# A change to a kernel

A Trainium2 kernel in Tile. Each change is traced through the code before it is run; then its result is given, and at the end why.

## The inputs

From the reference program:

~~~python
D_MODEL = 1024
BATCH = 1
SEQ = 512
DEPTH = 2
N_META = 16
EXPAND = 2
D_INNER = EXPAND * D_MODEL
GLA_HEADS = 4
GLA_DK = D_INNER // 2
GLA_DV = D_INNER
GLA_HK = GLA_DK // GLA_HEADS
GLA_HV = GLA_DV // GLA_HEADS
GLA_RANK = 16
GLA_TAU = 16.0
GLA_CHUNK = 64
GLA_PROJ = 2 * GLA_DK + GLA_DV + D_INNER + GLA_RANK
DIFF_HEAD_DIM = 128
DIFF_HEADS = D_INNER // (2 * DIFF_HEAD_DIM)
DIFF_PROJ = 4 * D_INNER
DIFF_QBLOCK = 128
REL_BUCKETS = 32
REL_MAX_EXACT = 16
REL_MAX_DIST = 128
EPS = 1e-6
N_GLA = (DEPTH + 1) // 2
N_DIFF = DEPTH // 2
kernel_name = "hybrid_gla_diffattn_meta_trunk"
_drawn_inputs = setup_inputs
def setup_inputs(seed: int = 0) -> dict:
    key = jax.random.key(seed)
    ks = jax.random.split(key, 16)
    nrm = jax.random.normal
    f32 = jnp.float32
    return {
        "x": nrm(ks[0], (BATCH, SEQ, D_MODEL), f32),
        "meta": nrm(ks[1], (N_META, D_MODEL), f32),
        "g_norm": 1.0 + 0.02 * nrm(ks[2], (DEPTH, D_MODEL), f32),
        "gla_w_in": nrm(ks[3], (N_GLA, D_MODEL, GLA_PROJ), f32) * D_MODEL ** -0.5,
        "gla_w_gate_up": nrm(ks[4], (N_GLA, GLA_RANK, GLA_DK), f32) * GLA_RANK ** -0.5,
        "gla_b_gate": 0.1 * nrm(ks[5], (N_GLA, GLA_DK), f32),
        "gla_gnorm": 1.0 + 0.02 * nrm(ks[6], (N_GLA, D_INNER), f32),
        "gla_w_out": nrm(ks[7], (N_GLA, D_INNER, D_MODEL), f32) * D_INNER ** -0.5,
        "diff_w_in": nrm(ks[8], (N_DIFF, D_MODEL, DIFF_PROJ), f32) * D_MODEL ** -0.5,
        "diff_lam": 0.1 * nrm(ks[9], (N_DIFF, 4, DIFF_HEAD_DIM), f32),
        "diff_gnorm": 1.0 + 0.02 * nrm(ks[10], (N_DIFF, 2 * DIFF_HEAD_DIM), f32),
        "diff_w_out": nrm(ks[11], (N_DIFF, D_INNER, D_MODEL), f32) * D_INNER ** -0.5,
        "rel_bias": 0.5 * nrm(ks[12], (REL_BUCKETS, DIFF_HEADS), f32),
        "g_final": 1.0 + 0.02 * nrm(ks[13], (D_MODEL,), f32),
    }
def setup_inputs(seed=0):
    import zlib
    import numpy as np
    out = dict(_drawn_inputs(seed))
    spreads = {}
    factors = {'gla_gnorm': 4.768, 'diff_gnorm': 8.0, 'g_final': 2.746}
    for name, (base, spread) in spreads.items():
        noise = np.random.default_rng([zlib.crc32(name.encode()), seed]).standard_normal(out[name].shape)
        drawn = base * np.exp(spread * noise) if base else spread * noise
        out[name] = __import__('jax').numpy.asarray(drawn.astype(out[name].dtype))
    for name, factor in factors.items():
        out[name] = (out[name] * factor).astype(out[name].dtype)
    return out
~~~

## The kernel

This version passes the check below.

~~~python
import math
from collections import deque
from contextlib import ExitStack
import numpy as np
import concourse.bass as bass
import concourse.tile as tile
from concourse import mybir
from concourse._compat import with_exitstack
F32 = mybir.dt.float32
F32R = mybir.dt.float32r
I32 = mybir.dt.int32
AF = mybir.ActivationFunctionType
ALU = mybir.AluOpType
AX = mybir.AxisListType
PSUM = bass.MemoryType.PSUM
P = 128
D = 1024
NM = 16
NR = 512
L = NM + NR
DI = 2048
KT = D // P
HT = L // 2
G_HEADS, G_HK, G_HV = 4, 256, 512
D_HEADS = 8
RANK = 16
EPS = 1e-6
LAM_INIT = 0.8 - 0.6 * math.exp(-0.3)
NEG = -1.0e30
DECAY_LIMIT = -60.0
NBUCK = 32
TLEN = 656
MASKS = ("diag", 1, 2, 4, 8, 16, 32, 64)
def shape_constants():
    ident = np.eye(P, dtype=np.float32)
    j, i = np.arange(P)[:, None], np.arange(P)[None, :]
    tri = (j <= i).astype(np.float32)
    levels = [ident]
    for s in MASKS[1:]:
        same = (j // (2 * s)) == (i // (2 * s))
        levels.append((same & (j % (2 * s) < s) & (i % (2 * s) >= s)).astype(np.float32))
    hot = np.zeros((NBUCK + 1, TLEN), np.float32)
    for t in range(TLEN):
        n = t - (P - 1)
        if n < 0:
            hot[NBUCK, t] = 1.0
        elif n < 16:
            hot[n, t] = 1.0
        else:
            large = 16 + int(math.log(n / 16.0) / math.log(8.0) * 16 + 1e-9)
            hot[min(large, NBUCK - 1), t] = 1.0
    return {"ident": ident, "tri": tri, "levels": np.stack(levels), "hot": hot}
class Weaver:
    def __init__(self):
        self.queue, self.late = deque(), []
    def add(self, gen):
        self.queue.append(gen)
        return gen
    def defer(self, us, fn):
        self.late.append([us, fn])
    def spent(self, us):
        for d in self.late:
            d[0] -= us
        while self.late and self.late[0][0] <= 0:
            self.late.pop(0)[1]()
    def fill(self, us):
        while us > 0 and self.queue:
            try:
                c = next(self.queue[0])
            except StopIteration:
                self.queue.popleft()
                continue
            us -= c
            self.spent(c)
    def finish(self, gen=None):
        while self.queue and (gen is None or gen in self.queue):
            self.fill(0.1)
    def flush(self):
        while self.late:
            self.late.pop(0)[1]()
class Weights:
    def __init__(self, load, split):
        self.load, self.split = load, split
        self.todo, self.raws, self.ready = deque(), deque(), deque()
    def want(self, key, subs):
        for i, sub in enumerate(subs):
            self.todo.append((key if i == 0 else None, sub))
    def ahead(self):
        if self.todo:
            key, sub = self.todo.popleft()
            if key is not None:
                self.raw = self.raws.popleft() if self.raws else self.load(*key)
                nxt = next((k for k, _ in self.todo if k is not None), None)
                if nxt is not None:
                    self.raws.append(self.load(*nxt))
            self.ready.append(self.split(self.raw, *sub))
    def take(self):
        if not self.ready:
            self.ahead()
        w = self.ready.popleft()
        if not self.ready:
            self.ahead()
        return w
@with_exitstack
def trunk(ctx, tc, x, meta, g_norm, gla_w_in, gla_w_gate_up, gla_b_gate, gla_gnorm, gla_w_out,
          diff_w_in, diff_lam, diff_gnorm, diff_w_out, rel_bias, g_final,
          c_ident, c_tri, c_levels, c_hot, out):
    nc = tc.nc
    act, dve, pe, pool, sp = nc.scalar, nc.vector, nc.tensor, nc.gpsimd, nc.sync
    ctx.enter_context(tc.manual_schedule(engines={mybir.EngineType.PE}))
    x = x[0]
    g_w_in, g_w_up, g_b, g_gn, g_w_out = (
        gla_w_in[0], gla_w_gate_up[0], gla_b_gate, gla_gnorm[0], gla_w_out[0])
    d_w_in, d_lam, d_gn, d_w_out = diff_w_in[0], diff_lam[0], diff_gnorm[0], diff_w_out[0]
    cp = ctx.enter_context(tc.tile_pool(name="cp", bufs=1))
    wp = ctx.enter_context(tc.tile_pool(name="wp", bufs=2))
    dp = ctx.enter_context(tc.tile_pool(name="dp", bufs=2, space=bass.MemoryType.DRAM))
    pp_pool = ctx.enter_context(tc.tile_pool(name="pp", bufs=2, space=PSUM))
    ps_pool = ctx.enter_context(tc.tile_pool(name="ps", bufs=4, space=PSUM))
    xp = ctx.enter_context(tc.tile_pool(name="xp", bufs=1))
    kp = ctx.enter_context(tc.tile_pool(name="kp", bufs=1))
    uid = [0]
    def T(p, shape, dt, tag, **kw):
        uid[0] += 1
        return p.tile(shape, dt, tag=tag, name=f"{tag}_{uid[0]}", **kw)
    def pp_tile():
        return T(pp_pool, [P, 2, 512], F32, "pp")
    def ps_tile():
        return T(ps_pool, [P, 512], F32, "ps")
    def h2(t):
        return t.rearrange("p (a b) -> p a b", a=2)
    def split(hi, lo, src, scale=None):
        if scale is None:
            act.activation(hi, src, AF.Copy)
            dve.tensor_tensor(lo, src, hi.bitcast(F32), op=ALU.subtract)
        else:
            act.activation(hi, src, AF.Copy, scale=scale)
            dve.scalar_tensor_tensor(lo, src, scale, hi.bitcast(F32), op0=ALU.mult, op1=ALU.subtract)
    def load_w(w, r0, nk, c0):
        ncol = 2048 // nk
        t = T(wp, [P, nk, ncol], F32, "raw")
        sp.dma_start(t, w[r0:r0 + nk * P, c0:c0 + ncol].rearrange("(k p) c -> p k c", p=P))
        return t
    def split_w(raw, ca):
        nk, ncol = raw.shape[1], raw.shape[2] // 2
        wh = T(wp, [P, nk, ncol], F32R, "wh")
        wl = T(wp, [P, nk, ncol], F32R, "wl")
        split(wh, wl, raw[:, :, ca:ca + ncol])
        return wh, wl
    W = Weaver()
    ws = Weights(load_w, split_w)
    def mm3(ps, a, b, first=True, last=True):
        pairs = ((a[0], b[0]), (a[0], b[1]), (a[1], b[0]))
        for n, (l, r) in enumerate(pairs):
            pe.matmul(ps, l, r, start=first and n == 0, stop=last and n == 2)
    def project(w, xs, n0, nn, banks, ks=range(KT)):
        (wh, wl), (xh, xl) = w, xs
        nk = wh.shape[1]
        for k in ks:
            for n, (a, b) in enumerate(((wh, xh), (wh, xl), (wl, xh))):
                for i, bank in enumerate(banks):
                    pe.matmul(bank, a[:, k, :], b[:, k, n0 + i * nn:n0 + (i + 1) * nn],
                              start=k == 0 and n == 0, stop=k == nk - 1 and n == 2)
            yield 3 * len(banks) * max(nn / 2400.0, 0.107)
    def run(gen):
        for _ in gen:
            pass
    def rstd_of(dst, ss, n, np_=P):
        dve.tensor_scalar(dst, ss, 1.0 / n, EPS, op0=ALU.mult, op1=ALU.add)
        pool.tensor_tensor(dst, dst, mhalf[:np_, :dst.shape[1]], op=ALU.pow)
    BLK = [(0, NM)] + [(NM + P * b, P) for b in range(4)]
    class Head:
        pass
    xh = T(xp, [P, KT, L], F32R, "xh")
    xl = T(xp, [P, KT, L], F32R, "xl")
    xs = (xh, xl)
    b_all = T(kp, [P, KT, L], F32, "keep")
    gctx = ctx.enter_context(ExitStack())
    hp = gctx.enter_context(tc.tile_pool(name="hp", bufs=1))
    hT = T(hp, [P, KT, L], F32, "hT")
    gp = gctx.enter_context(tc.tile_pool(name="gp", bufs=1))
    tp = gctx.enter_context(tc.tile_pool(name="tp", bufs=5))
    def tmp():
        return T(tp, [P, L], F32, "t")
    xt = []
    for b, tag in enumerate(("S", "qs", "ks", "qsh", "qsl")):
        t0, n = BLK[b]
        t = T(gp, [P, D], F32, tag)
        sp.dma_start(t[:n], meta if b == 0 else x[(b - 1) * P:b * P])
        xt.append(t)
    ident = cp.tile([P, P], F32, name="ident")
    sp.dma_start(ident, c_ident)
    g_sb = cp.tile([P, 2, KT], F32, name="g_sb")
    sp.dma_start(g_sb, g_norm.rearrange("l (k p) -> p l k", p=P))
    glr_raw = T(gp, [P, KT, RANK], F32, "z")
    sp.dma_start(glr_raw, g_w_in[:, 6144:6160].rearrange("(k p) c -> p k c", p=P))
    wup = T(gp, [P, D], F32, "S1")
    dve.memset(wup, 0.0)
    for r in (0, 32, 64):
        sp.dma_start(wup[r:r + RANK], g_w_up)
    for r in (16, 80):
        sp.dma_start(wup[r:r + 1], g_b)
    tri = cp.tile([P, P], F32, name="tri")
    sp.dma_start(tri, c_tri)
    gn_sb = cp.tile([P, 16], F32, name="gn_sb")
    sp.dma_start(gn_sb, g_gn.rearrange("(k p) -> p k", p=P))
    dg_sb = cp.tile([P, 2], F32, name="dg_sb")
    sp.dma_start(dg_sb, d_gn.rearrange("(k p) -> p k", p=P))
    ones = cp.tile([P, P], F32, name="ones")
    dve.memset(ones, 1.0)
    one1 = ones[:, 0:1]
    mhalf = cp.tile([P, 8], F32, name="mhalf")
    dve.memset(mhalf, -0.5)
    act.preload_act_table_set("natural_log_exp_and_others")
    def want_cols(w, cols):
        for c in cols:
            ws.want((w, 0, KT, c), [(0,), (P,)])
    xn = []
    for b, (t0, n) in enumerate(BLK):
        sq = pp_tile()
        ss = T(tp, [P, 2], F32, "st")
        act.activation(sq[:n], h2(xt[b][:n]), AF.Square, accum_out=ss[:n, 0:1])
        rstd_of(ss[:n, 1:2], ss[:n, 0:1], D, n)
        halves = [T(gp, [P, 512], F32, f"y{i}", bufs=4) for i in range(2)] if b else [T(gp, [P, D], F32, "S0")]
        for i, t in enumerate(halves):
            w = t.shape[1]
            dve.tensor_scalar(t[:n], xt[b][:n, i * w:(i + 1) * w], ss[:n, 1:2], None, op0=ALU.mult)
        xn.append(halves)
    for b, (t0, n) in enumerate(BLK):
        pt = pp_tile()
        v = pt.rearrange("p a (k c) -> p (a k) c", k=4)
        for k in range(KT):
            pe.transpose(v[:, k, :n], xt[b][:n, k * P:(k + 1) * P], ident[:n, :n])
        act.activation(hT[:, :, t0:t0 + n], v[:, :, :n], AF.Copy)
    pm = ps_tile()
    for k in range(KT):
        pe.transpose(pm[:, k * NM:(k + 1) * NM], xn[0][0][:NM, k * P:(k + 1) * P], ident[:NM, :NM])
    xm = tmp()[:, :KT * NM].rearrange("p (k m) -> p k m", k=KT)
    dve.tensor_tensor(xm, pm[:, :KT * NM].rearrange("p (k m) -> p k m", k=KT),
                      g_sb[:, 0, :].unsqueeze(2).to_broadcast([P, KT, NM]), op=ALU.mult)
    split(xh[:, :, :NM], xl[:, :, :NM], xm)
    for k in range(KT):
        pt = ps_tile()
        for b in range(1, 5):
            pe.transpose(pt[:, (b - 1) * P:b * P], xn[b][k // 4][:, (k % 4) * P:(k % 4 + 1) * P], ident)
        split(xh[:, k, NM:], xl[:, k, NM:], pt, scale=g_sb[:, 0, k:k + 1])
    def proj_full(done, xs=xs):
        w = ws.take()
        pp = pp_tile()
        yield from project(w, xs, 0, HT, [pp[:, 0, :HT], pp[:, 1, :HT]])
        done(pp[:, :, :HT])
    def q_gla_qk(hd, s):
        c = 256 * hd
        want_cols(g_w_in, [c, 1024 + c])
        def gen():
            s.qs = T(gp, [P, 2, L], F32, "qs")
            s.ks = T(gp, [P, 2, L], F32, "ks")
            for dst, sc, sign in ((s.qs, 1.0 / 16.0, 1.0), (s.ks, 1.0, -1.0)):
                for i in range(2):
                    e = tmp()
                    src = b_all[:, 2 * hd + i, :]
                    if sign < 0:
                        dve.tensor_scalar(e, src, DECAY_LIMIT, None, op0=ALU.max)
                        src = e
                    act.activation(e, src, AF.Exp, scale=sign)
                    def done(pp):
                        dve.scalar_tensor_tensor(h2(dst[:, i, :]), pp, sc, h2(e), op0=ALU.mult, op1=ALU.mult)
                    yield from proj_full(done)
        return W.add(gen())
    def to_tokens(vt, blocks):
        pq = pp_tile()
        for b, (t0, n) in enumerate(blocks):
            o = pq[:NM, 1, :P] if b == 0 else pq[:, 0, (b - 1) * P:b * P]
            pe.transpose(o, vt[:, t0:t0 + n], ident)
        return pq[:, 0, :], pq[:NM, 1, :P]
    def q_gla_v(hd, s):
        want_cols(g_w_in, [2048 + 512 * hd, 2048 + 512 * hd + 256])
        def gen():
            s.v = [[T(gp, [P, 512], F32R, f"v{i}", bufs=5) for _ in range(5)] for i in range(2)]
            for m in range(4):
                def done(pp, m=m):
                    vt = tmp()
                    act.activation(h2(vt), pp, AF.Copy)
                    def post():
                        pt, pm = to_tokens(vt, BLK)
                        cs = slice(m * P, (m + 1) * P)
                        split(s.v[0][0][:NM, cs], s.v[1][0][:NM, cs], pm)
                        for b in range(1, 5):
                            split(s.v[0][b][:, cs], s.v[1][b][:, cs], pt[:, (b - 1) * P:b * P])
                    W.defer(1.4, post)
                yield from proj_full(done)
        return W.add(gen())
    def q_gla_z(hd, s):
        want_cols(g_w_in, [4096 + 512 * hd, 4096 + 512 * hd + 256])
        def gen():
            s.z = T(gp, [P, 4, L], F32, "z")
            for m in range(4):
                def done(pp, m=m):
                    e, zg = tmp(), tmp()
                    act.activation(h2(e), pp, AF.Tanh, scale=0.5)
                    act.activation(h2(zg), pp, AF.Copy, scale=gn_sb[:, 4 * hd + m:4 * hd + m + 1])
                    dve.scalar_tensor_tensor(s.z[:, m, :], e, 1.0, zg, op0=ALU.add, op1=ALU.mult)
                yield from proj_full(done)
        return W.add(gen())
    def q_gla_out(hd, s, sink=None):
        for i in range(2):
            ws.want((g_w_out, 512 * hd, 4, 512 * i), [(0,), (256,)])
        def gen():
            for c in range(4):
                wh, wl = ws.take()
                for mm in range(2):
                    m = 2 * c + mm
                    pp = pp_tile()
                    for k in range(4):
                        for n, (a, yy) in enumerate(((wh, s.y[0]), (wh, s.y[1]), (wl, s.y[0]))):
                            for i in range(2):
                                pe.matmul(pp[:, i, :HT], a[:, k, mm * P:(mm + 1) * P], yy[k][:, i * HT:(i + 1) * HT],
                                          start=k == 0 and n == 0, stop=k == 3 and n == 2)
                        yield 0.68
                    dve.tensor_tensor(h2(hT[:, m, :]), h2(hT[:, m, :]), pp[:, :, :HT], op=ALU.add)
                    if sink is not None:
                        sink(m)
        return W.add(gen())
    heads = [Head() for _ in range(G_HEADS)]
    q_gla_v(0, heads[0])
    tri16 = cp.tile([P, P], F32R, name="tri16")
    dve.tensor_scalar(tri16, tri, 1.0 / 16.0, None, op0=ALU.mult)
    ones_r = cp.tile([P, P], F32R, name="ones_r")
    dve.tensor_copy(ones_r, ones)
    glr = [T(gp, [P, KT, 96], F32R, tag) for tag in ("kd", "kdt0")]
    for t in glr:
        dve.memset(t.bitcast(F32), 0.0)
    for c in (0, 32, 64):
        split(glr[0][:, :, c:c + RANK], glr[1][:, :, c:c + RANK], glr_raw)
    pg = pp_tile()
    run(project(glr, xs, 0, HT, [pg[:96, 0, :HT], pg[:96, 1, :HT]]))
    gs = T(gp, [P, L], F32R, "a0")
    gh = T(gp, [P, L], F32R, "a1")
    dve.memset(gs.bitcast(F32), 1.0)
    act.activation(h2(gs[0:RANK]), pg[0:RANK, :, :HT], AF.Copy)
    act.activation(h2(gs[64:64 + RANK]), pg[64:64 + RANK, :, :HT], AF.Copy)
    act.activation(h2(gh[32:32 + RANK]), pg[32:32 + RANK, :, :HT], AF.Copy)
    dve.tensor_tensor(h2(gs[32:32 + RANK]), pg[32:32 + RANK, :, :HT], h2(gh[32:32 + RANK]).bitcast(F32), op=ALU.subtract)
    wur = T(gp, [P, D], F32R, "kdt1")
    act.activation(wur, wup, AF.Copy)
    dve.tensor_tensor(wur[64:96], wup[64:96], wur[64:96].bitcast(F32), op=ALU.subtract)
    W.fill(2.0)
    lgs = {}
    def decay_u(b):
        t0, n = BLK[b]
        e = T(gp, [P, D], F32, ("qs", "ks")[b % 2])
        lh = T(gp, [P, D], F32R, ("qsh", "S")[b % 2])
        ll = T(gp, [P, D], F32R, ("qsl", "S0")[b % 2])
        for i in range(2):
            pu = ps_tile()
            pe.matmul(pu[:n], gs[:, t0:t0 + n], wur[:, 512 * i:512 * (i + 1)], start=True, stop=True)
            ei = e[:n, 512 * i:512 * (i + 1)]
            act.activation(ei, pu[:n], AF.Abs)
            act.activation(ei, ei, AF.Exp, scale=-1.0)
            act.activation(ei, ei, AF.Ln, bias=one1[:n])
            dve.scalar_tensor_tensor(ei, pu[:n], 0.0, ei, op0=ALU.min, op1=ALU.subtract)
        split(lh[:n], ll[:n], e[:n])
        lgs[b] = lh, ll
    def decay_sum(b):
        t0, n = BLK[b]
        lh, ll = lgs.pop(b)
        for i in range(2):
            pb = ps_tile().rearrange("p (k c) -> p k c", k=4)
            for k in range(4):
                cs = slice((4 * i + k) * P, (4 * i + k + 1) * P)
                pe.matmul(pb[:, k, :n], lh[:n, cs], tri16[:n, :n], start=True, stop=False)
                pe.matmul(pb[:, k, :n], ll[:n, cs], tri16[:n, :n], start=False, stop=True)
            dve.tensor_copy(b_all[:, 4 * i:4 * i + 4, t0:t0 + n], pb[:, :, :n])
    decay_u(0)
    for b in range(5):
        W.fill(2.0)
        if b < 4:
            decay_u(b + 1)
        W.fill(2.0)
        decay_sum(b)
    eL = T(hp, [P, KT, 5], F32, "eL")
    act.activation(eL, b_all[:, :, NM - 1::P], AF.Exp)
    fl = T(hp, [P, 2], F32, "fl")
    dve.tensor_scalar(gn_sb, gn_sb, 0.5, None, op0=ALU.mult)
    dve.tensor_reduce(fl[:, 0:1], b_all[:, :, NM - 1::P], axis=AX.XY, op=ALU.min)
    dve.tensor_scalar(fl[:, 1:2], fl[:, 0:1], DECAY_LIMIT, None, op0=ALU.is_lt)
    W.fill(2.0)
    pf = ps_tile()
    pe.matmul(pf[0:1, 0:1], fl[:, 1:2], one1, start=True, stop=True)
    fi = T(hp, [1, 1], I32, "fi")
    dve.tensor_copy(fi, pf[0:1, 0:1])
    def steep_scores(hd, s):
        qk = T(gp, [P, 2, L], F32, "qsh")
        acc = tmp()
        dve.memset(acc, 0.0)
        for i in range(2):
            bt = b_all[:, 2 * hd + i, :]
            for which in range(2):
                c = 1024 * which + 256 * hd + i * P
                raw = T(gp, [P, KT, P], F32, "S")
                sp.dma_start(raw, g_w_in[:, c:c + P].rearrange("(k p) c -> p k c", p=P))
                wt = [T(gp, [P, KT, P], F32R, f"S{j}") for j in range(2)]
                split(wt[0], wt[1], raw)
                pp = pp_tile()
                run(project(wt, xs, 0, HT, [pp[:, 0, :HT], pp[:, 1, :HT]]))
                dve.tensor_scalar(h2(qk[:, which, :]), pp[:, :, :HT], 1.0 / 16.0 if which == 0 else 1.0, None, op0=ALU.mult)
            e = tmp()
            for t0, n in BLK[:4]:
                dve.tensor_tensor(e[:, t0:t0 + n], bt[:, t0:t0 + n],
                                  bt[:, t0 + n - 1:t0 + n].to_broadcast([P, n]), op=ALU.subtract)
            act.activation(e[:, :400], e[:, :400], AF.Exp, scale=-1.0)
            dve.tensor_tensor(s.kd[:, i, :], qk[:, 1, :400], e[:, :400], op=ALU.mult)
            for lv, half in enumerate(MASKS):
                mk = T(tp, [P, P], F32, "mk", bufs=1)
                sp.dma_start(mk, c_levels[lv])
                for t0, n, nb in ((0, NM, 1), (NM, NR, 4)):
                    if half == "diag":
                        qe, ke = qk[:, 0, t0:t0 + n], qk[:, 1, t0:t0 + n]
                    else:
                        if 2 * half > n:
                            continue
                        g = 2 * half
                        e, ket = tmp(), tmp()
                        bv = bt[:, t0:t0 + n].rearrange("p (a g) -> p a g", g=g)
                        dve.tensor_tensor(e[:, :n].rearrange("p (a g) -> p a g", g=g), bv,
                                          bv[:, :, half - 1:half].to_broadcast([P, n // g, g]), op=ALU.subtract)
                        act.activation(e[:, :n], e[:, :n], AF.Abs)
                        act.activation(e[:, :n], e[:, :n], AF.Exp, scale=-1.0)
                        dve.tensor_tensor(ket[:, :n], qk[:, 1, t0:t0 + n], e[:, :n], op=ALU.mult)
                        dve.tensor_tensor(e[:, :n], qk[:, 0, t0:t0 + n], e[:, :n], op=ALU.mult)
                        qe, ke = e[:, :n], ket[:, :n]
                    ps = ps_tile()
                    c = n // nb
                    for b in range(nb):
                        pe.matmul(ps[:c, b * c:(b + 1) * c], ke[:, b * c:(b + 1) * c], qe[:, b * c:(b + 1) * c],
                                  start=True, stop=True)
                    r = tmp()
                    dve.tensor_tensor(r[:c, :n].rearrange("p (b c) -> p b c", b=nb),
                                      ps[:c, :n].rearrange("p (b c) -> p b c", b=nb),
                                      mk[:c, :c].unsqueeze(1).to_broadcast([c, nb, c]), op=ALU.mult)
                    dve.tensor_tensor(acc[:c, t0:t0 + n], acc[:c, t0:t0 + n], r[:c, :n], op=ALU.add)
        split(s.a[0][:, NM:], s.a[1][:, NM:], acc[:, NM:])
        split(s.a[0][:NM, :NM], s.a[1][:NM, :NM], acc[:NM, :NM])
    def gla_scores(hd, s):
        s.a = [T(gp, [P, L], F32R, f"a{i}") for i in range(2)]
        s.kd = T(gp, [P, 2, 400], F32, "kd")
        for i in range(2):
            dve.tensor_scalar(s.kd[:, i, :NM], s.ks[:, i, :NM], eL[:, 2 * hd + i, 0:1], None, op0=ALU.mult)
            dve.tensor_tensor(s.kd[:, i, NM:].rearrange("p (b c) -> p b c", b=3),
                              s.ks[:, i, NM:400].rearrange("p (b c) -> p b c", b=3),
                              eL[:, 2 * hd + i, 1:4].unsqueeze(2).to_broadcast([P, 3, P]), op=ALU.mult)
        for t0, n, nb in ((0, NM, 1), (NM, NR, 4)):
            ps = ps_tile()
            c = n // nb
            for b in range(nb):
                ta = t0 + b * c
                for i in range(2):
                    pe.matmul(ps[:c, b * c:(b + 1) * c], s.ks[:, i, ta:ta + c], s.qs[:, i, ta:ta + c],
                              start=i == 0, stop=i == 1)
            r = tmp()
            dve.tensor_tensor(r[:c, :n].rearrange("p (b c) -> p b c", b=nb),
                              ps[:c, :n].rearrange("p (b c) -> p b c", b=nb),
                              tri[:c, :c].unsqueeze(1).to_broadcast([c, nb, c]), op=ALU.mult)
            split(s.a[0][:c, t0:t0 + n], s.a[1][:c, t0:t0 + n], r[:c, :n])
    def gla_ready(hd, s):
        s.q2 = [T(gp, [P, 2, L], F32R, t) for t in ("qsh", "qsl")]
        for i in range(2):
            split(s.q2[0][:, i, :], s.q2[1][:, i, :], s.qs[:, i, :])
        s.k2 = [T(gp, [P, 4, 256], F32R, f"kdt{i}") for i in range(2)]
        for i in range(2):
            pt, pm = ps_tile(), ps_tile()
            for b, (t0, n) in enumerate(BLK[:4]):
                o = pm[:NM, :P] if b == 0 else pt[:, (b - 1) * P:b * P]
                pe.transpose(o, s.kd[:, i, t0:t0 + n], ident)
            split(s.k2[0][:NM, 0, i * P:(i + 1) * P], s.k2[1][:NM, 0, i * P:(i + 1) * P], pm[:NM, :P])
            split(s.k2[0][:, 1:4, i * P:(i + 1) * P], s.k2[1][:, 1:4, i * P:(i + 1) * P],
                  pt[:, :384].rearrange("p (b c) -> p b c", b=3))
    def gla_blocks(hd, s, fill):
        s.y = [[T(gp, [P, L], F32R, f"y{i}", bufs=4) for _ in range(4)] for i in range(2)]
        S = T(gp, [P, 2, 512], F32, "S")
        def update(b):
            t0, n = BLK[b]
            for i in range(2):
                pS = ps_tile()
                mm3(pS, [s.k2[j][:n, b, i * P:(i + 1) * P] for j in range(2)], [s.v[j][b][:n] for j in range(2)])
                if b == 0:
                    dve.tensor_copy(S[:, i, :], pS)
                else:
                    dve.scalar_tensor_tensor(S[:, i, :], S[:, i, :], eL[:, 2 * hd + i, b:b + 1], pS,
                                             op0=ALU.mult, op1=ALU.add)
        def state():
            s.S = [T(gp, [P, 2, 512], F32R, f"S{i}") for i in range(2)]
            for i in range(2):
                split(s.S[0][:, i, :], s.S[1][:, i, :], S[:, i, :])
        def output(b):
            t0, n = BLK[b]
            po = ps_tile()
            mm3(po[:n], [s.a[i][:n, t0:t0 + n] for i in range(2)], [s.v[j][b][:n] for j in range(2)], True, b == 0)
            if b:
                for i in range(2):
                    mm3(po[:n], [s.q2[j][:, i, t0:t0 + n] for j in range(2)], [s.S[j][:, i, :] for j in range(2)],
                        False, i == 1)
            on = tmp()[:, :512]
            st = T(tp, [P, 2], F32, "st")
            act.activation(on[:n], po[:n], AF.Square, accum_out=st[:n, 0:1])
            rstd_of(st[:n, 1:2], st[:n, 0:1], G_HV, n)
            act.activation(on[:n], po[:n], AF.Copy, scale=st[:n, 1:2])
            return on
        def rows(b, on):
            t0, n = BLK[b]
            pt = ps_tile()
            for m in range(4):
                pe.transpose(pt[:, m * n:(m + 1) * n], on[:n, m * P:(m + 1) * P], ident[:n, :n])
            y = tmp()[:, :512].rearrange("p (m c) -> p m c", m=4)
            dve.tensor_tensor(y[:, :, :n], pt[:, :4 * n].rearrange("p (m c) -> p m c", m=4),
                              s.z[:, :, t0:t0 + n], op=ALU.mult)
            for m in range(4):
                split(s.y[0][m][:, t0:t0 + n], s.y[1][m][:, t0:t0 + n], y[:, m, :n])
        prev = None
        for b in range(5):
            if b < 4:
                update(b)
            W.fill(fill)
            if prev is not None:
                rows(b - 1, prev)
            prev = output(b)
            if b < 4:
                state()
            W.fill(fill)
        W.fill(1.0)
        rows(4, prev)
    q_gla_z(0, heads[0])
    q_gla_qk(0, heads[0])
    W.finish()
    W.flush()
    steep = nc.values_load(fi[0:1, 0:1], min_val=0, max_val=P)
    for hd in range(G_HEADS):
        s = heads[hd]
        if hd:
            q_gla_v(hd, s)
            q_gla_z(hd, s)
            W.fill(2.0)
        gla_scores(hd, s)
        W.fill(6.0)
        W.flush()
        with tc.If(steep > 0):
            steep_scores(hd, s)
        W.fill(2.0)
        gla_ready(hd, s)
        W.finish()
        W.flush()
        if hd < G_HEADS - 1:
            q_gla_qk(hd + 1, heads[hd + 1])
        gla_blocks(hd, s, 1.5)
        if hd < G_HEADS - 1:
            q_gla_out(hd, s)
    xh2 = T(xp, [P, KT, L], F32R, "xh")
    xl2 = T(xp, [P, KT, L], F32R, "xl")
    xs2 = (xh2, xl2)
    hacc = T(kp, [P, 4, D], F32, "keep")
    prs = [ps_tile(), ps_tile()]
    def boundary(m):
        split(xh2[:, m, :], xl2[:, m, :], hT[:, m, :], scale=g_sb[:, 1, m:m + 1])
        sq = tmp()
        act.activation(sq, hT[:, m, :], AF.Square)
        sh = T(gp, [P, 2, L], F32R, "qsh")
        split(sh[:, 0, :], sh[:, 1, :], sq)
        def post():
            for i in range(2):
                for j in range(2):
                    pe.matmul(prs[i][:, :HT], ones_r, sh[:, j, i * HT:(i + 1) * HT],
                              start=m == 0 and j == 0, stop=m == KT - 1 and j == 1)
            pt = ps_tile()
            for b in range(4):
                pe.transpose(pt[:, b * P:(b + 1) * P], hT[:, m, NM + b * P:NM + (b + 1) * P], ident)
            act.activation(hacc[:, :, m * P:(m + 1) * P], pt.rearrange("p (b c) -> p b c", b=4), AF.Copy)
        W.defer(2.6, post)
    def want_diff(c):
        ws.want((d_w_in, 0, KT, c), [(0,), (P,)])
    q_gla_out(G_HEADS - 1, s, boundary)
    want_diff(3 * DI)
    W.finish()
    z0 = pp_tile()
    zw = [ws.take(), ws.take()]
    for part in (range(6), range(6, KT)):
        for i in range(2):
            for c in project(zw[i], xs2, NM, NR, [z0[:, i, :]], part):
                W.spent(c)
    W.flush()
    rb = T(kp, [P, L], F32, "rb")
    sums = tmp()
    for i in range(2):
        act.activation(sums[:, i * HT:(i + 1) * HT], prs[i][:, :HT], AF.Copy)
    pc = ps_tile()
    for b, (t0, n) in enumerate(BLK):
        pe.matmul(pc[:n, b:b + 1], sums[:, t0:t0 + n], ident[:, 0:1], start=True, stop=True)
    rt = T(kp, [P, 5], F32, "rt")
    dve.memset(rt, 1.0)
    dve.tensor_scalar(rt[:, 1:5], pc[:, 1:5], 1.0 / D, EPS, op0=ALU.mult, op1=ALU.add)
    dve.tensor_scalar(rt[:NM, 0:1], pc[:NM, 0:1], 1.0 / D, EPS, op0=ALU.mult, op1=ALU.add)
    pool.tensor_tensor(rt, rt, mhalf[:, :5], op=ALU.pow)
    pb1, pb2 = ps_tile(), ps_tile()
    for b, (t0, n) in enumerate(BLK):
        rc = T(tp, [P, P], F32, "rc", bufs=2)
        dve.tensor_scalar(rc[:n], ones[:n], rt[:n, b:b + 1], None, op0=ALU.mult)
        pe.matmul(pb2[:, :n] if b == 0 else pb1[:, (b - 1) * P:b * P], rc[:n], ident[:n, :n], start=True, stop=True)
    act.activation(rb[:, :NM], pb2[:, :NM], AF.Copy)
    act.activation(rb[:, NM:], pb1, AF.Copy)
    gctx.close()
    ep = ctx.enter_context(tc.tile_pool(name="ep", bufs=2))
    tab = T(ep, [NBUCK + 1, D_HEADS], F32, "tab", bufs=1)
    dve.memset(tab, NEG)
    sp.dma_start(tab[:NBUCK], rel_bias)
    hot = T(ep, [NBUCK + 1, TLEN], F32, "ze", bufs=1)
    sp.dma_start(hot, c_hot)
    pbias = [ps_tile(), ps_tile()]
    bsb = T(ep, [D_HEADS, TLEN], F32, "zt", bufs=1)
    for i in range(2):
        cs = slice(i * (TLEN // 2), (i + 1) * (TLEN // 2))
        pe.matmul(pbias[i][:D_HEADS, :TLEN // 2], tab, hot[:, cs], start=True, stop=True)
        dve.tensor_copy(bsb[:, cs], pbias[i][:D_HEADS, :TLEN // 2])
    bdr = T(dp, [D_HEADS, TLEN], F32, "bdr")
    sp.dma_start(bdr, bsb)
    def bias_tile(hd):
        t = T(ep, [P, L], F32, "T")
        row = bdr[hd:hd + 1, :]
        src = bass.AP(row.tensor, row.offset, [[1, P], [1, L]])
        sp.dma_start(t, src)
        return t
    lamb = T(ep, [P, 4, P], F32, "p", bufs=4)
    sp.dma_start(lamb, d_lam.partition_broadcast(P))
    lt = T(ep, [P, 2, P], F32, "p", bufs=4)
    dve.tensor_tensor(lt, lamb[:, 0::2, :], lamb[:, 1::2, :], op=ALU.mult)
    lam2 = T(ep, [P, 2], F32, "lam2", bufs=1)
    dve.tensor_reduce(lam2, lt, axis=AX.X, op=ALU.add)
    act.activation(lam2, lam2, AF.Exp)
    lam = T(ep, [P, 1], F32, "lam", bufs=1)
    dve.tensor_tensor(lam, lam2[:, 0:1], lam2[:, 1:2], op=ALU.subtract)
    dve.tensor_scalar(lam, lam, LAM_INIT, None, op0=ALU.add)
    dgs = T(ep, [P, 2], F32, "dgs", bufs=1)
    dve.tensor_scalar(dgs, dg_sb, 0.5 * (1.0 - LAM_INIT), None, op0=ALU.mult)
    gfin = T(ep, [P, D], F32, "gfin", bufs=1)
    sp.dma_start(gfin, g_final.partition_broadcast(P))
    qr = T(ep, [P, 4], F32, "qr", bufs=1)
    dve.tensor_scalar(qr, rt[:, 1:5], float(P) ** -0.5, None, op0=ALU.mult)
    rbr = rb[:, NM:].unsqueeze(1).to_broadcast([P, 2, NR])
    RBLK = [(NR, NM)] + [(NR - P * (j + 1), P) for j in range(4)]
    def proj_real(done):
        pp = pp_tile()
        for i in range(2):
            yield from project(ws.take(), xs2, NM, NR, [pp[:, i, :]])
        done(pp)
    def gate(s, pp):
        zt = T(ep, [P, 2, NR], F32, "zt", bufs=1)
        dve.tensor_tensor(zt, pp, rbr, op=ALU.mult)
        e = T(ep, [P, 2, NR], F32, "ze", bufs=1)
        act.activation(e, zt, AF.Tanh, scale=0.5)
        s.z = T(ep, [P, 2, NR], F32, "z")
        for m in range(2):
            act.activation(zt[:, m, :], zt[:, m, :], AF.Copy, scale=dgs[:, m:m + 1])
        dve.scalar_tensor_tensor(s.z, e, 1.0, zt, op0=ALU.add, op1=ALU.mult)
    def q_diff_z(hd, s):
        want_diff(3 * DI + 256 * hd)
        return W.add(proj_real(lambda pp: gate(s, pp)))
    def q_diff_proj(hd, s):
        c = 256 * hd
        for base in (2 * DI, DI, 0):
            want_diff(base + c)
        def gen():
            s.T = bias_tile(hd)
            s.v = [T(ep, [P, 5, 256], F32R, f"v{i}") for i in range(2)]
            for m in range(2):
                def done(pp, m=m):
                    vt = T(ep, [P, L], F32, "t", bufs=3)
                    dve.tensor_tensor(h2(vt[:, ::-1]), pp, h2(rb), op=ALU.mult)
                    def post():
                        pt, pm = to_tokens(vt, RBLK)
                        cs = slice(m * P, (m + 1) * P)
                        split(s.v[0][:NM, 0, cs], s.v[1][:NM, 0, cs], pm)
                        split(s.v[0][:, 1:, cs], s.v[1][:, 1:, cs], pt.rearrange("p (b c) -> p b c", b=4))
                    W.defer(1.4, post)
                yield from proj_full(done, xs2)
            yield 0.0
            s.k = [T(ep, [P, 2, L], F32R, f"k{i}", bufs=1) for i in range(2)]
            for i in range(2):
                def done(pp, i=i):
                    kt = T(ep, [P, L], F32, "t", bufs=3)
                    dve.tensor_tensor(h2(kt[:, ::-1]), pp, h2(rb), op=ALU.mult)
                    split(s.k[0][:, i, :], s.k[1][:, i, :], kt)
                yield from proj_full(done, xs2)
            def done_q(pp):
                s.q = [T(ep, [P, 2, NR], F32R, f"q{i}", bufs=1) for i in range(2)]
                split(s.q[0], s.q[1], pp)
            yield from proj_real(done_q)
        return W.add(gen())
    def diff_steps(hd, s, ys):
        def scores(b):
            r = Head()
            r.nk = nk = NM + P * (b + 1)
            r.ta, r.b = b * P, b
            r.st = st = T(ep, [P, 8], F32, "st", bufs=4)
            r.p = []
            ko = L - nk
            for m in range(2):
                p = T(ep, [P, L], F32, "p", bufs=4)
                for c0, c1 in ([(0, nk)] if nk <= 512 else [(0, HT), (HT, L)]):
                    ps = ps_tile()
                    mm3(ps[:, :c1 - c0], [s.q[j][:, m, r.ta:r.ta + P] for j in range(2)],
                        [s.k[j][:, m, ko + c0:ko + c1] for j in range(2)])
                    dve.scalar_tensor_tensor(p[:, c0:c1], ps[:, :c1 - c0], qr[:, b:b + 1], s.T[:, c0:c1],
                                             op0=ALU.mult, op1=ALU.add)
                dve.tensor_reduce(st[:, m:m + 1], p[:, :nk], axis=AX.X, op=ALU.max, negate=True)
                act.activation(p[:, :nk], p[:, :nk], AF.Exp, bias=st[:, m:m + 1], accum_out=st[:, 2 + m:3 + m])
                r.p.append(p[:, :nk])
            dve.reciprocal(st[:, 4:6], st[:, 2:4])
            dve.tensor_tensor(st[:, 5:6], st[:, 5:6], lam, op=ALU.mult)
            dve.tensor_scalar(r.p[1], r.p[1], st[:, 5:6], None, op0=ALU.mult)
            dve.scalar_tensor_tensor(r.p[0], r.p[0], st[:, 4:5], r.p[1], op0=ALU.mult, op1=ALU.subtract)
            return r
        def turn(r):
            b, a = r.b, r.p[0]
            pt, pm = ps_tile(), ps_tile()
            for j in range(b + 1):
                pe.transpose(pt[:, j * P:(j + 1) * P], a[:, j * P:(j + 1) * P], ident)
            pe.transpose(pm[:NM, :P], a[:, r.nk - NM:], ident)
            r.am = [T(ep, [NM, P], F32R, f"am{i}") for i in range(2)]
            r.aT = [T(ep, [P, 512], F32R, f"aT{i}") for i in range(2)]
            w = (b + 1) * P
            split(r.aT[0][:, :w], r.aT[1][:, :w], pt[:, :w])
            split(r.am[0], r.am[1], pm[:NM, :P])
        def values(r):
            b = r.b
            po = ps_tile()[:, :256]
            for j in range(b + 1):
                mm3(po, [r.aT[i][:, j * P:(j + 1) * P] for i in range(2)],
                    [s.v[i][:, b - j + 1, :] for i in range(2)], j == 0, False)
            mm3(po, r.am, [s.v[i][:NM, 0, :] for i in range(2)], False, True)
            r.on = T(ep, [P, 256], F32, "on")
            act.activation(r.on, po, AF.Square, accum_out=r.st[:, 6:7])
            rstd_of(r.st[:, 7:8], r.st[:, 6:7], 256)
            act.activation(r.on, po, AF.Copy, scale=r.st[:, 7:8])
        def rows(r):
            pt = ps_tile()
            for m in range(2):
                pe.transpose(pt[:, m * P:(m + 1) * P], r.on[:, m * P:(m + 1) * P], ident)
            y = T(ep, [P, 2, P], F32, "yt")
            cs = slice(r.ta, r.ta + P)
            dve.tensor_tensor(y, pt[:, :256].rearrange("p (m c) -> p m c", m=2), s.z[:, :, cs], op=ALU.mult)
            split(ys[0][:, :, cs], ys[1][:, :, cs], y)
        R = {}
        def A(b):
            R[b] = scores(b)
        B, C, E = (lambda b: turn(R[b])), (lambda b: values(R[b])), (lambda b: rows(R[b]))
        o = (3, 2, 1, 0)
        seq = [(A, 0), (A, 1), (B, 0), (A, 2), (C, 0), (B, 1), (E, 0), (A, 3), (C, 1), (B, 2), (E, 1), (C, 2), (B, 3),
               (E, 2), (C, 3), (E, 3)]
        return [(f, o[i]) for f, i in seq], E
    def out_part(ws2, ys, b, i, ps):
        wh, wl = ws2[i]
        for k in range(2):
            mm3(ps, [ys[j][:, k, b * P:(b + 1) * P] for j in range(2)], [wh[:, k, :], wl[:, k, :]], k == 0, k == 1)
        hc = hacc[:, b, 512 * i:512 * (i + 1)]
        dve.tensor_tensor(hc, hc, ps, op=ALU.add)
    def want_out(hd):
        ws.want((d_w_out, 256 * hd, 2, 0), [(0,), (512,)])
    def q_diff_out(hd, ys):
        want_out(hd)
        def gen():
            for i in range(2):
                w = {i: ws.take()}
                for b in range(4):
                    if b % 2 == 0:
                        pp = pp_tile()
                    out_part(w, ys, b, i, pp[:, b % 2, :])
                    yield 1.3
        return W.add(gen())
    def final_rows(b, w, ys):
        pp = pp_tile()
        o = T(ep, [P, D], F32, "ze" if b % 2 else "zt", bufs=1)
        st = T(ep, [P, 4], F32, "fst")
        for i in range(2):
            out_part(w, ys, b, i, pp[:, i, :])
            act.activation(o[:, 512 * i:512 * (i + 1)], hacc[:, b, 512 * i:512 * (i + 1)], AF.Square,
                           accum_out=st[:, i:i + 1])
        dve.tensor_tensor(st[:, 2:3], st[:, 0:1], st[:, 1:2], op=ALU.add)
        rstd_of(st[:, 3:4], st[:, 2:3], D)
        for n in range(2):
            cs = slice(512 * n, 512 * (n + 1))
            dve.scalar_tensor_tensor(o[:, cs], hacc[:, b, cs], st[:, 3:4], gfin[:, cs], op0=ALU.mult, op1=ALU.mult)
            sp.dma_start(out[0, b * P:(b + 1) * P, cs], o[:, cs])
    heads = [Head() for _ in range(D_HEADS)]
    gate(heads[0], z0)
    q_diff_proj(0, heads[0])
    W.finish()
    W.flush()
    ys = []
    for hd in range(D_HEADS):
        ys.append([T(ep, [P, 2, NR], F32R, f"y{i}", bufs=3) for i in range(2)])
        steps, done_step = diff_steps(hd, heads[hd], ys[-1])
        last = hd == D_HEADS - 1
        per = 3.6
        if not last:
            if hd >= 2:
                q_diff_out(hd - 2, ys[hd - 2])
            q_diff_z(hd + 1, heads[hd + 1])
            proj = q_diff_proj(hd + 1, heads[hd + 1])
        else:
            q_diff_out(hd - 2, ys[hd - 2])
            q_diff_out(hd - 1, ys[hd - 1])
            want_out(hd)
            per = 1.5
        wl = None
        for f, b in steps:
            f(b)
            if last and f is done_step:
                if wl is None:
                    W.finish()
                    W.flush()
                    wl = [ws.take(), ws.take()]
                W.late.append([0.8, (lambda b=b: final_rows(b, wl, ys[-1]))])
                W.spent(0.4)
            W.fill(per)
        W.finish()
        W.flush()
_INS = ["x", "meta", "g_norm", "gla_w_in", "gla_w_gate_up", "gla_b_gate", "gla_gnorm", "gla_w_out",
        "diff_w_in", "diff_lam", "diff_gnorm", "diff_w_out", "rel_bias", "g_final"]
def build(shapes):
    import concourse.bacc as bacc
    nc = bacc.Bacc("TRN2", target_bir_lowering=False, num_devices=1)
    args = [nc.dram_tensor(f"in_{n}_dram", shp, F32, kind="ExternalInput").ap() for n, shp in shapes]
    args.append(nc.dram_tensor("out_0_dram", (1, NR, D), F32, kind="ExternalOutput").ap())
    with tile.TileContext(nc) as tc:
        trunk(tc, *args)
    return nc
def arrays_of(inputs):
    arrays = {n: np.ascontiguousarray(inputs[n]) for n in _INS}
    arrays.update(shape_constants())
    return arrays
def kernel(**inputs):
    from concourse.bass_utils import run_bass_kernel_spmd
    arrays = arrays_of(inputs)
    nc = build([(n, a.shape) for n, a in arrays.items()])
    r = run_bass_kernel_spmd(nc, [{f"in_{n}_dram": a for n, a in arrays.items()}], core_ids=[0])
    return r.results[0]["out_0_dram"]
~~~

## The check

Each version is built for the chip and then run in the instruction-level simulator with its race detector on. The run must end, and the outputs must be finite and agree with the reference within bounds. A version can fail by a data race, a semaphore race, a deadlock, NaN or inf, wrong values, a read of memory that it has not written, or a refusal by the build. The simulator fills memory that was never written with NaN and refuses most reads of bytes that still belong to an earlier tile. Tile gives a tile its slot at its first write; tiles of one tag take their slots in the order in which the code first writes them, while other ready work may be reordered; a deadlock over slots is found when the kernel is built.

## Change 1, to the kernel above

~~~diff
--- before.py
+++ after.py
@@ -192,7 +192,7 @@
     sp.dma_start(ident, c_ident)
     g_sb = cp.tile([P, 2, KT], F32, name="g_sb")
     sp.dma_start(g_sb, g_norm.rearrange("l (k p) -> p l k", p=P))
-    glr_raw = T(gp, [P, KT, RANK], F32, "z")
+    glr_raw = T(gp, [P, KT, RANK], F32, "a0")
     sp.dma_start(glr_raw, g_w_in[:, 6144:6160].rearrange("(k p) c -> p k c", p=P))
     wup = T(gp, [P, D], F32, "S1")
     dve.memset(wup, 0.0)
@@ -290,16 +290,22 @@
                     W.defer(1.4, post)
                 yield from proj_full(done)
         return W.add(gen())
-    def q_gla_z(hd, s):
-        want_cols(g_w_in, [4096 + 512 * hd, 4096 + 512 * hd + 256])
+    def gla_gate(hd, s, m, src):
+        e, zg = tmp(), tmp()
+        act.activation(h2(e), src, AF.Tanh, scale=0.5)
+        act.activation(h2(zg), src, AF.Copy, scale=gn_sb[:, 4 * hd + m:4 * hd + m + 1])
+        dve.scalar_tensor_tensor(s.z[:, m, :], e, 1.0, zg, op0=ALU.add, op1=ALU.mult)
+    def q_gla_z(hd, s, half, raw=False):
+        want_cols(g_w_in, [4096 + 512 * hd + 256 * half])
         def gen():
-            s.z = T(gp, [P, 4, L], F32, "z")
-            for m in range(4):
+            if half == 0:
+                s.z = T(gp, [P, 4, L], F32, "z")
+            for m in (2 * half, 2 * half + 1):
                 def done(pp, m=m):
-                    e, zg = tmp(), tmp()
-                    act.activation(h2(e), pp, AF.Tanh, scale=0.5)
-                    act.activation(h2(zg), pp, AF.Copy, scale=gn_sb[:, 4 * hd + m:4 * hd + m + 1])
-                    dve.scalar_tensor_tensor(s.z[:, m, :], e, 1.0, zg, op0=ALU.add, op1=ALU.mult)
+                    if raw:
+                        dve.tensor_copy(h2(s.z[:, m, :]), pp)
+                    else:
+                        gla_gate(hd, s, m, pp)
                 yield from proj_full(done)
         return W.add(gen())
     def q_gla_out(hd, s, sink=None):
@@ -323,6 +329,8 @@
         return W.add(gen())
     heads = [Head() for _ in range(G_HEADS)]
     q_gla_v(0, heads[0])
+    q_gla_z(0, heads[0], 0, raw=True)
+    q_gla_z(0, heads[0], 1, raw=True)
     tri16 = cp.tile([P, P], F32R, name="tri16")
     dve.tensor_scalar(tri16, tri, 1.0 / 16.0, None, op0=ALU.mult)
     ones_r = cp.tile([P, P], F32R, name="ones_r")
@@ -334,8 +342,8 @@
         split(glr[0][:, :, c:c + RANK], glr[1][:, :, c:c + RANK], glr_raw)
     pg = pp_tile()
     run(project(glr, xs, 0, HT, [pg[:96, 0, :HT], pg[:96, 1, :HT]]))
-    gs = T(gp, [P, L], F32R, "a0")
-    gh = T(gp, [P, L], F32R, "a1")
+    gs = T(gp, [P, L], F32R, "a1")
+    gh = T(gp, [P, L], F32R, "a0")
     dve.memset(gs.bitcast(F32), 1.0)
     act.activation(h2(gs[0:RANK]), pg[0:RANK, :, :HT], AF.Copy)
     act.activation(h2(gs[64:64 + RANK]), pg[64:64 + RANK, :, :HT], AF.Copy)
@@ -529,7 +537,9 @@
             W.fill(fill)
         W.fill(1.0)
         rows(4, prev)
-    q_gla_z(0, heads[0])
+    W.finish()
+    for m in range(4):
+        gla_gate(0, heads[0], m, h2(heads[0].z[:, m, :]))
     q_gla_qk(0, heads[0])
     W.finish()
     W.flush()
@@ -538,8 +548,11 @@
         s = heads[hd]
         if hd:
             q_gla_v(hd, s)
-            q_gla_z(hd, s)
-            W.fill(2.0)
+            if hd < G_HEADS - 1 or True:
+                q_gla_out(hd - 1, heads[hd - 1])
+            for half in range(2):
+                q_gla_z(hd, s, half)
+            W.fill(4.0)
         gla_scores(hd, s)
         W.fill(6.0)
         W.flush()
@@ -552,8 +565,7 @@
         if hd < G_HEADS - 1:
             q_gla_qk(hd + 1, heads[hd + 1])
         gla_blocks(hd, s, 1.5)
-        if hd < G_HEADS - 1:
-            q_gla_out(hd, s)
+        W.finish()
     xh2 = T(xp, [P, KT, L], F32R, "xh")
     xl2 = T(xp, [P, KT, L], F32R, "xl")
     xs2 = (xh2, xl2)
~~~

### Trace

**Step 1. The hunks.**
- H1: `glr_raw` moves from tag "z" to tag "a0" in `gp` (bufs=1).
- H2: the gate arithmetic becomes `gla_gate`. `q_gla_z` takes `half` and `raw`, and `s.z` is allocated at `half == 0`. Tags "z", "t", "pp", "raw", "wh", "wl".
- H3: two raw z projections of head 0 are queued behind `q_gla_v(0)`.
- H4: `gs` takes "a1" and `gh` takes "a0".
- H5: `W.finish()`, then four in-place `gla_gate` calls on `heads[0].z`.
- H6: for hd≥1 the queue becomes v(hd), out(hd−1), z half 0, z half 1, with fill 4.0.
- H7: `q_gla_out` after `gla_blocks` is replaced by `W.finish()`.

**Step 2. Tags a0 and a1 (H1, H4).** The order on "a0" is `glr_raw`, `gh`, then `s.a[0]`. The readers of `glr_raw` are the three `split(glr[0]..., glr_raw)` calls, all traced before `gh` is written from `pg`. `pg` already depends on those splits, so no cycle forms. On "a1", `gs` is last read in `decay_u(4)`, long before `gla_scores(0)` writes `s.a[1]`. `glr_raw` is 8·16·4 = 512 B against 528·4 = 2112 B, so neither slot grows. Both chains are linear.

**Step 3. How far the fills reach before the decay ends (H3).** One `proj_full` yields 8 × 3·2·max(264/2400, 0.107) = 8 × 0.66. A `fill(2.0)` goes 1.34, 0.68, 0.02, −0.64, so it consumes 4 yields. There are 1 + 10 + 1 = 12 fills, giving 48 yields. The v projection takes 32 yields. Yields 33–40 are z m=0 and 41–48 are z m=1.

The `done` of m=1 needs one more `next`, so the z(0) m=1 `pp` tile is open across `pf`. That is a "ps" tile, and the decay code uses only `ps_tile`, so the two "pp" slots are not contested. H5's `W.finish()` completes m=1, 2 and 3.

**Step 4. Deferred v posts.** `done` of v m=3 runs at the `next` that ends the generator and defers 1.4. Three z yields (1.98) fire it. `to_tokens` then takes a "pp" slot while z m=0 holds the other. The slot it takes belonged to v m=3, whose reader `act.activation(h2(vt), pp)` is already traced. The next z projection takes the slot of `pq`, whose splits are traced. Two slots suffice.

**Step 5. Is `gn_sb` halved before it is read?** `dve.tensor_scalar(gn_sb, gn_sb, 0.5, ...)` is traced after the decay loop. The raw path reads only `pp`: `dve.tensor_copy(h2(s.z[:, m, :]), pp)`. The `gla_gate` calls of H5 stand where the old `q_gla_z(0)` stood, after the halving. The scale is right for head 0, and heads 1–3 are later still.

**Step 6. In-place gate (H5).** `h2(heads[0].z[:, m, :])` is [128, 2, 264] in SBUF, the layout of `pp[:, :, :HT]`. All four m are written by the raw copies before this, through `W.finish()`. Both activations read z[m], and the DVE instruction that overwrites z[m] takes `e` and `zg` as inputs, so it follows both reads. ScalarE reading SBUF f32 with a [P,1] scale is legal. The raw copy has one PSUM input on VectorE. The "t" tag has 5 slots; each pair is consumed within its call, and no `vt` is pending by step 4. The values equal the old ones.

**Step 7. Weight order.** `ws.want` runs at queue time and `ws.take` runs in generator order, with `W.queue` first in, first out. Head 0 order is v (2 keys), z0, z1, then qk. Each z half wants one key of two subs and takes twice: column 4096+512hd+256·half, sub 0 or 128, which matches m = 2·half, 2·half+1. For hd≥1 the order is v, out (2 keys × 2 subs, 4 takes), z, z, and wants and takes agree. H7's `W.finish()` drains qk(hd+1) before new wants arrive. When `todo` empties, `raws` is empty, since `nxt` was None, and the next key loads directly.

**Step 8. Out(hd−1) moved behind v(hd) (H6).** Does anything overwrite `y` of hd−1 first? The tags "y0" and "y1" are first rewritten in `rows` of `gla_blocks(hd)`, after the `W.finish()` that follows `gla_ready`. Out(hd−1) is fully traced by then. Coverage: out(0..2) come from hd=1..3 (the `or True` makes the test constant), and out(3) comes from the `boundary` call. Each head is added to `hT` once, in order. `s` in that generator is `heads[hd - 1]`, passed explicitly.

**Step 9. Single-slot tags.** "z" for head hd is first written after `rows(4, prev)` of hd−1 read the old one. The five slots each of "v0" and "v1" are rewritten after `output(4)` of hd−1. "qs" and "ks" for hd+1 are queued as before and now finish before `gla_scores(hd+1)`. `s.qs` of hd was last read in `gla_ready(hd)`. No writer is traced before its predecessor's last reader.

**Step 10. What is open across `tc.If` (H6).** The new code enters the loop with an empty queue.
- `fill(4.0)` takes 7 yields (7·0.66 = 4.62).
- `fill(6.0)` takes 10 (9·0.66 = 5.94 leaves 0.06). The total is 17.
- So v m=0 and m=1 are done, and m=2 has issued k=0 into an open "pp" tile with a taken `wh`/`wl` pair.
- Post m=0 fired in time. Post m=1 was deferred at `next` 17 and is fired by `W.flush()`, using the other slot.

Inside the block, `steep_scores` takes "pp" tiles one at a time, each read before the next is written. One free slot serves them in turn, since Tile assigns the slot at first write. The block touches neither "wh"/"wl" nor any bank of the open group. The two tiles occupy different banks, so their `start=True` clears no bit of the open sum.

Was a tile open in the old code too? `gla_blocks` fills ten times 1.5 (3 yields each) plus 1.0 (2 yields), 32 yields, which covers qk exactly. The old loop then ran `fill(2.0)` and `fill(6.0)` into out(hd−1): 3 + 9 = 12 yields of 0.68. The twelfth is k=3 of m=2, before its `tensor_tensor` add. A "pp" tile and a weight pair were live across the block there as well, so the slot demand is the same: one held, one free.

One difference remains: the open accumulation group now has matmuls on both sides of the block. The Trainium skill (PSUM) states that the written-bits stay set until a first matmul covers that bank, and none does. For hd=0 the queue is empty at the block. With these inputs the decay is about −0.05 per token over 128 tokens, far above −60, so the block is skipped at run time.

**Step 11. After the block.** `fill(2.0)`, then `gla_ready` on "ps" tiles, `W.finish()` and `W.flush()`. The last v post fires during the out yields. Each out `pp` is added to `hT` before the following-but-one tile is written. Space is unchanged, since no tag grows.

**Step 12. Weighing.** No certain fault was found. The riskiest new access is the "pp" tile of v m=2, accumulating across `tc.If`. It is closed by `steep_scores` needing only one slot at a time and by disjoint banks. The second risk, reading `gn_sb` before halving, is closed by `raw=True` and the late `gla_gate`. A slot deadlock at build around the block is the remaining possibility. The forecast is a pass.

Verdict before the run: it passes the check (chance of passing: 82 in 100).

### Result

The version deadlocked.

~~~text
DeadlockException: Deadlock detected!
Tile wh_560_3342 (needed by I-3344, InstActivation from kernel.py::134) is waiting for a slot of tag 'wh' of pool 'wp' (bufs=2); all of that tag's slots are held by wh_409_2560, wh_414_2631.
Tile pp_423_2668 (needed by I-2658, BassTileConditionalBlock from kernel.py::559) is waiting for a slot of tag 'pp' of pool 'pp' (bufs=2); only 1 of that tag's slots is held (by pp_416_2635), but this control-flow block can't start until as many are free as its body uses.
Tile raw_570_3485 (needed by I-3486, InstDMACopy from kernel.py::142) is waiting for a slot of tag 'raw' of pool 'wp' (bufs=2); all of that tag's slots are held by raw_408_2558, raw_559_3340.
If the tiles on a line above must be live at the same time, raise bufs= for their tag or give some of them another tag.
  line 854, in kernel: nc = build([(n, a.shape) for n, a in arrays.items()])
  line 844, in build: with tile.TileContext(nc) as tc:
~~~

## Trying a fix

The block line holds pp_416: with hd=1, `W.fill(4.0)` gives 7 yields and `W.fill(6.0)` 10, so v m=2 has issued only k=0. PE is scheduled by hand, so k=1 to 7 stay behind `tc.If`, whose body likely needs both "pp" slots. The wh line's wh_409 and wh_414, likely the v m=2 and m=3 weights, wait behind it too, and the raw line follows. Formerly 12 yields of out ended at k=3 of m=2; only a DVE add was left, free to move ahead. H6, with v first, set this off. A repair must close every v projection and its evacuation before the block. Ending on k=7 would leave `vt` behind the body's "t" tiles. Queueing out and z later lets `W.finish()` stop cleanly.

~~~diff
--- before.py
+++ after.py
@@ -549,14 +549,14 @@
         if hd:
             q_gla_v(hd, s)
-            if hd < G_HEADS - 1 or True:
-                q_gla_out(hd - 1, heads[hd - 1])
-            for half in range(2):
-                q_gla_z(hd, s, half)
             W.fill(4.0)
         gla_scores(hd, s)
-        W.fill(6.0)
+        W.finish()
         W.flush()
         with tc.If(steep > 0):
             steep_scores(hd, s)
+        if hd:
+            q_gla_out(hd - 1, heads[hd - 1])
+            for half in range(2):
+                q_gla_z(hd, s, half)
         W.fill(2.0)
         gla_ready(hd, s)
~~~

All 32 v yields, the final `done` and the posts now precede the block, so no "pp", "wh" or "wl" tile has PE work on both sides. The order v, out, z, z stays, and takes still match wants; `todo` and `raws` are empty before out is queued. Out still reads `y` before `gla_blocks` rewrites it. No tag grows. The remaining risk is a second fault hidden by this one, such as the in-place gate. Chance of passing: 88 in 100.

The patched version passed the check.

The run confirms that the patched version builds and passes; it was not run on a chip. The patch cures the fault and keeps v, out, z, z. "must close every v projection" is too strong as a rule: it is enough that no open "pp" tile awaits work that cannot run before the block, be it PE work or an evacuation into a tile such as `vt`. In the printed generator, though, the `next` that runs one `done` also issues k=0 of the following m, so a stop inside v always leaves a tile open unless a yield is added between them. Given up are fill work behind the block for v m=2 and m=3, and the early load of out's weights. No other `tc.If` is printed.

## Why change 1 failed

The message gives the rule: for a tag whose tiles the body uses are all allocated in the body, as with "pp" here, a control-flow block starts only when as many slots are free as its body uses. Slots handed over one by one inside the body therefore do not let it start. What protected the original lines is that the held tile awaited only the VectorE add into `hT`, which could likely run before the block and free the slot. The PSUM banks themselves do not conflict.

On a chip. The build stops while the instructions are being ordered, so no program exists and nothing reaches a chip.

The trace in hindsight. Step 10 counted 17 yields correctly and found the open tile, then closed on "One free slot serves them in turn". It assumed that a block needs its slots one at a time, as straight-line code does.

It also leaned on the old code: "so the slot demand is the same: one held, one free". The slots held were equal, but the work still owed on them was not. The step noted matmuls on both sides of the block but tested only the written-bits, and never visited the `tc.manual_schedule` line.

That the block is skipped at run time is beside the point, since the deadlock is found at build. Step 12 repeats the closure and names a slot deadlock around the block only as a remaining possibility. The yield counts in steps 3 and 10 hold, and the patched version showed no second fault.

To carry over. When a change shifts how far interleaved work has advanced at a `tc.If`, list each tile still open there whose tag the body also allocates, and check whether its remaining instructions, the evacuation included, can run before the block. Then compare the slots of that tag left free with the number that the body uses; a held tile does harm only where too few are left. Matmuls traced after the block under a manual TensorE schedule likely cannot, so the slot stays held.
